# A change to a kernel

A Trainium2 kernel in Tile. Each change is traced through the code before it is run; then its result is given, and at the end why.

## The inputs

From the reference program:

~~~python
D_MODEL = 1024
BATCH = 1
SEQ = 512
DEPTH = 2
MIX_WIDTH = D_MODEL // 2
N_BRANCH = 3
A_HEAD_DIM = 64
A_HEADS = MIX_WIDTH // A_HEAD_DIM
A_WIDTH = A_HEADS * A_HEAD_DIM
A_RANK_W = 64
A_RANK_A = 64
A_RANK_G = 128
A_GN_EPS = 64e-5
B_KEY_DIM = 128
B_VAL_DIM = 128
B_HEADS = MIX_WIDTH // B_VAL_DIM
B_WIDTH = B_HEADS * B_VAL_DIM
B_CHUNK = 64
C_HEAD_DIM = 64
C_HEADS = MIX_WIDTH // C_HEAD_DIM
C_KV_HEADS = 2
C_WIDTH = C_HEADS * C_HEAD_DIM
IDX_HEADS = 4
IDX_DIM = C_HEAD_DIM
TOPK_MAX = 256
Q_BLOCK = 128
ROPE_THETA = 10000.0
D_FF = 2816
CONV_WIDTH = 3
NORM_EPS = 1e-6
A_COLS = 3 * A_WIDTH + A_RANK_W + A_RANK_A + A_RANK_G
B_COLS = 4 * B_WIDTH
C_COLS = C_WIDTH + 2 * C_KV_HEADS * C_HEAD_DIM + IDX_HEADS * IDX_DIM + IDX_DIM + IDX_HEADS
GATE_COLS = N_BRANCH * D_MODEL
IN_COLS = A_COLS + B_COLS + C_COLS + GATE_COLS
kernel_name = 'hybrid_rwkv7_hgrn2_dsa_block'
F32 = jnp.float32
_drawn_inputs = setup_inputs
def setup_inputs(seed: int = 0) -> dict:
    key = jax.random.key(seed)
    ks = iter(jax.random.split(key, 32))
    def nrm(shape, scale):
        return jax.random.normal(next(ks), shape, F32) * scale
    def uni(shape, lo, hi):
        return jax.random.uniform(next(ks), shape, F32, lo, hi)
    f2 = 2 * D_FF
    return {
        'x': nrm((BATCH, SEQ, D_MODEL), 1.0),
        'norm_mix_g': 1.0 + nrm((DEPTH, D_MODEL), 0.02),
        'w_in': nrm((DEPTH, D_MODEL, IN_COLS), D_MODEL ** -0.5),
        'a_mu': uni((DEPTH, A_COLS), 0.0, 1.0),
        'a_w0': uni((DEPTH, A_WIDTH), -5.0, 0.0),
        'a_w_up': nrm((DEPTH, A_RANK_W, A_WIDTH), 0.5 * A_RANK_W ** -0.5),
        'a_a0': nrm((DEPTH, A_WIDTH), 0.5),
        'a_a_up': nrm((DEPTH, A_RANK_A, A_WIDTH), 0.5 * A_RANK_A ** -0.5),
        'a_g_up': nrm((DEPTH, A_RANK_G, A_WIDTH), A_RANK_G ** -0.5),
        'a_k_k': 0.85 + nrm((DEPTH, A_WIDTH), 0.05),
        'a_k_a': 1.0 + nrm((DEPTH, A_WIDTH), 0.05),
        'a_r_k': nrm((DEPTH, A_HEADS, A_HEAD_DIM), 0.1),
        'a_gn_g': 1.0 + nrm((DEPTH, A_WIDTH), 0.02),
        'a_gn_b': nrm((DEPTH, A_WIDTH), 0.02),
        'b_lb_logits': nrm((DEPTH, B_HEADS * B_KEY_DIM), 1.0),
        'b_gn_g': 1.0 + nrm((DEPTH, B_WIDTH), 0.02),
        'w_branch': nrm((DEPTH, N_BRANCH, MIX_WIDTH, D_MODEL), MIX_WIDTH ** -0.5),
        'w_o': nrm((DEPTH, D_MODEL, D_MODEL), D_MODEL ** -0.5),
        'norm_ffn_g': 1.0 + nrm((DEPTH, D_MODEL), 0.02),
        'w_up': nrm((DEPTH, D_MODEL, f2), D_MODEL ** -0.5),
        'conv_w': nrm((DEPTH, CONV_WIDTH, f2), CONV_WIDTH ** -0.5),
        'conv_b': nrm((DEPTH, f2), 0.02),
        'w_down': nrm((DEPTH, D_FF, D_MODEL), D_FF ** -0.5),
        'norm_final_g': 1.0 + nrm((D_MODEL,), 0.02),
    }
def setup_inputs(seed=0):
    import zlib
    import numpy as np
    out = dict(_drawn_inputs(seed))
    spreads = {}
    factors = {'a_w_up': 3.794,
     'a_k_k': 3.387,
     'a_gn_g': 5.715,
     'a_gn_b': 5.148,
     'b_gn_g': 5.258,
     'norm_final_g': 8.461,
     'norm_ffn_g': 5.02,
     'conv_b': 4.824}
    for name, (base, spread) in spreads.items():
        noise = np.random.default_rng([zlib.crc32(name.encode()), seed]).standard_normal(out[name].shape)
        drawn = base * np.exp(spread * noise) if base else spread * noise
        out[name] = __import__('jax').numpy.asarray(drawn.astype(out[name].dtype))
    for name, factor in factors.items():
        out[name] = (out[name] * factor).astype(out[name].dtype)
    return out
~~~

## The kernel

This version passes the check below. Parts that the changes do not touch are left out, as marked.

~~~python
import math
from contextlib import ExitStack, contextmanager
import numpy as np
import concourse.bass as bass
import concourse.tile as tile
from concourse import mybir
from concourse._compat import with_exitstack
F32 = mybir.dt.float32
F32R = mybir.dt.float32r
I32 = mybir.dt.int32
AF = mybir.ActivationFunctionType
ALU = mybir.AluOpType
PSUM = bass.MemoryType.PSUM
P = 128
D = 1024
T = 512
KT = D // P
DEPTH = 2
MW = 512
D_FF = 2816
NF = D_FF // P
A0, B0, C0, G0 = 0, 1792, 3840, 4932
NORM_EPS = 1e-6
A_GN_EPS = 64e-5
CH = 64
NCH = T // CH
NEG = -1e30
FILL = -3e38
SENT = -3.3e38
TOPK = 128
NT, NRAW, NHL, NRT = 46, 3, 5, 3
class Meter:
    def __init__(self, engine):
        self.engine, self.t, self.slack = engine, 0.0, 0.0
    def matmul(self, out, lhsT, rhs, **kw):
        m, n = (math.prod(a.shape[1:]) for a in (lhsT, rhs))
        if rhs.dtype == F32R:
            cost = max(n, 256) / 2400
        else:
            cost = max(n / 600, 0.2 if m > 64 else 0.025)
        self.t += cost
        self.slack += cost * max(0.0, 1.0 - lhsT.shape[0] * m / 8192)
        return self.engine.matmul(out, lhsT, rhs, **kw)
    def transpose(self, *args, **kw):
        self.t += 0.11
        return self.engine.transpose(*args, **kw)
# ... lines 47 to 50 left out
    def step(gen):
        t0, s0 = meter.t, meter.slack
        try:
            wait = next(gen)
        except StopIteration:
            wait = None
        return meter.t - t0, meter.slack - s0, wait
# ... lines 58 to 93 left out
BURST = 0.3
def shape_constants():
    p = np.arange(P)
    cols, parts = {}, []
    def add(name, a):
        a = np.ascontiguousarray(a, np.float32).reshape(P, -1)
        cols[name] = (sum(x.shape[1] for x in parts), a.shape[1])
        parts.append(a)
# ... lines 102 to 123 left out
    rope = np.stack([cos[p % 32], np.where(p[:, None] % 64 < 32, -1.0, 1.0) * sin[p % 32]])
    return np.concatenate(parts, 1), cols, np.ascontiguousarray(rope, np.float32)
CONST, CCOL, ROPE = shape_constants()
CHEAD = CCOL["headsum"][0]
VEC, CONV = {}, 4 * 2 * NF
def _vec_cols():
    at = 0
    for name, n in (("norm_mix_g", 8), ("a_mu", 14), ("a_w0", 4), ("a_a0", 4), ("a_k_k", 4), ("a_k_a", 4),
                    ("a_r_k", 4), ("a_gn_g", 4), ("a_gn_b", 4), ("lb0", 4), ("lb1", 4), ("b_gn_g", 4),
                    ("norm_ffn_g", 8), ("norm_final_g", 8)):
        VEC[name] = (at, n)
        at += n
    return at
NVEC = _vec_cols()
def lay_vectors(g):
    cols = []
    for lay in range(DEPTH):
        rows = {"lb0": g["b_lb_logits"][0], "lb1": g["b_lb_logits"][lay], "norm_final_g": g["norm_final_g"]}
        for name in VEC:
            v = rows[name] if name in rows else g[name][lay]
            cols.append(v.reshape(-1, P).T)
        for j in range(3):
            cols.append(g["conv_w"][lay, j].reshape(-1, P).T)
        cols.append(g["conv_b"][lay].reshape(-1, P).T)
    return np.ascontiguousarray(np.concatenate(cols, 1))
@with_exitstack
def tile_hybrid_trunk(ctx: ExitStack, tc: tile.TileContext, x, vectors, w_in, a_w_up, a_a_up, a_g_up, w_branch, w_o,
# ... lines 151 to 153 left out
    cp = ctx.enter_context(tc.tile_pool(name="cp", bufs=1))
    hp = ctx.enter_context(tc.tile_pool(name="hp", bufs=1))
    wp = ctx.enter_context(tc.tile_pool(name="wp", bufs=2))
    mm = ctx.enter_context(tc.tile_pool(name="mm", bufs=2, space=PSUM))
    lx = [ctx.enter_context(tc.tile_pool(name=f"lx{i}", bufs=3, space=PSUM)) for i in range(2)]
# ... lines 159 to 161 left out
    def prio(kind):
        at[now[-1]] = tc.cur_priority
        now.append(kind)
        tc.cur_priority = at[kind]
        try:
            yield
        finally:
            at[now.pop()] = tc.cur_priority
            tc.cur_priority = at[now[-1]]
    def bank():
        return mm.tile([P, T], F32, name="acc")
    def lane_bank(i):
        return lambda: lx[i].tile([P, T], F32, name=f"lane{i}")
    mbank = lane_bank(0)
    headsel = None
    def tap(name, ap, lo=None):
        if taps and name in taps:
            nc.sync.dma_start(taps[name], ap)
    cst = cp.tile([P, CONST.shape[1]], F32, name="cst")
    vct = cp.tile([P, vectors.shape[1]], F32, name="vct")
    act.dma_start(vct, vectors)
    act.dma_start(cst[:, :CHEAD], consts[:, :CHEAD])
    def cc(name):
        o, n = CCOL[name]
        return cst[:, o:o + n]
# ... lines 187 to 189 left out
    mk = cp.tile([P, 5, 32], I32, name="upmask")
    def row_tiles(tag, dt=F32):
        return [hp.tile([P, T], dt, name=f"{tag}{k}") for k in range(KT)]
# ... lines 193 to 196 left out
    pbd = [cp.tile([P, 4, P], F32, name=f"pbd{i}") for i in range(2)]
    for t_ in pbd:
        pool.memset(t_, 0.0)
    def rsqrt(y, t, x):
        dve.tensor_scalar(y.bitcast(I32), x.bitcast(I32), 1, None, op0=ALU.logical_shift_right)
        dve.tensor_scalar(y.bitcast(I32), y.bitcast(I32), -1, 0x5f3759df, op0=ALU.mult, op1=ALU.add)
        for _ in range(3):
            dve.tensor_mul(t, y, y)
            dve.scalar_tensor_tensor(t, t, -0.5, x, op0=ALU.mult, op1=ALU.mult)
            dve.scalar_tensor_tensor(y, t, 1.5, y, op0=ALU.add, op1=ALU.mult)
    def group_sums(ps, sq, sel, n):
        for w in range(4):
            pe.matmul(ps[:, n * w:n * w + n], sq[:, w * P:(w + 1) * P], sel, start=True, stop=True)
    def spread(ps, y, n):
        m = P // n
        for w in range(4):
            for i in range(n):
                pe.matmul(ps[m * i:m * i + m, w * P:(w + 1) * P], y[:, n * w + i:n * w + i + 1].to_broadcast([P, m]),
                          ident, start=True, stop=True)
    def split(hi, lo, src, eng=None):
        act.copy(hi, src)
        (eng or pool).tensor_sub(lo, src, hi.bitcast(F32))
    ahead = []
    def wload(src):
        if ahead:
            return ahead.pop(0)
        kk, n = src.shape[0] // P, src.shape[1]
        per = max(512 // n, 1)
        parts = []
        with prio("feed"):
            raw = wp.tile([P, 1024], F32, name="wraw", bufs=NRAW)
            vr = raw[:, :kk * n].rearrange("p (k n) -> p k n", n=n)
            nc.sync.dma_start(vr, src.rearrange("(k p) n -> p k n", p=P))
            for k0 in range(0, kk, per):
                k1 = min(k0 + per, kk)
                hi = wp.tile([P, 512], F32R, name="whi", bufs=NHL)
                lo = wp.tile([P, 512], F32R, name="wlo", bufs=NHL)
                vh, vl = (t_[:, :(k1 - k0) * n].rearrange("p (k n) -> p k n", n=n) for t_ in (hi, lo))
                split(vh, vl, vr[:, k0:k1])
                parts += [(vh[:, k], vl[:, k]) for k in range(k1 - k0)]
        return parts
    def big(ps, src, xh, xl, k0=0, first=True, last=True, c0=0, w=None):
        w = w or wload(src)
        n = ps.shape[0]
        for k, (wh, wl) in enumerate(w):
            pe.matmul(ps, wh[:, c0:c0 + n], xh[k0 + k], start=first and k == 0, stop=False)
            pe.matmul(ps, wh[:, c0:c0 + n], xl[k0 + k], start=False, stop=False)
            pe.matmul(ps, wl[:, c0:c0 + n], xh[k0 + k], start=False, stop=last and k == len(w) - 1)
            yield 0.0
    vecs = []
    for lay in range(depth):
        o = lay * (NVEC + CONV)
        vecs.append((vct[:, o:o + NVEC], vct[:, o + NVEC:o + NVEC + CONV].rearrange("p (a b) -> p a b", a=4),
                     cp.tile([P, 64], F32, name=f"vex{lay}")))
    def col(lay, name, i=0):
        o, _ = VEC[name]
        return vecs[lay][0][:, o + i:o + i + 1]
    EX = {}
# ... lines 255 to 257 left out
    def ex(lay, name, i=0):
        o, _ = EX[name]
        return vecs[lay][2][:, o + i:o + i + 1]
    def derive(lay):
        v, _, e = vecs[lay]
        def vv(name):
            o, n = VEC[name]
            return v[:, o:o + n]
        def ee(name):
            o, n = EX[name]
            return e[:, o:o + n]
# ... lines 269 to 274 left out
        if lay > 0:
            d = cp.tile([P, 12], F32, name=f"lbt{lay}")
# ... lines 277 to 284 left out
    for lay in range(depth):
        derive(lay)
    class Norm:
        def __init__(self, pool_, lay, name, hh=None, hl=None):
            self.pool, self.lay, self.name, self.hh, self.hl = pool_, lay, name, hh, hl
            self.acc = pool_.tile([P, T], F32, name="nacc", bufs=1)
        def take(self, k):
            g = col(self.lay, self.name, k)
            act.activation(self.hh[k], h[k], AF.Copy, scale=g)
            dve.scalar_tensor_tensor(self.hl[k], h[k], g, self.hh[k].bitcast(F32), op0=ALU.mult, op1=ALU.subtract)
            self.square(k)
        def square(self, k):
            if k == 0:
                act.activation(self.acc, h[k], AF.Square)
            else:
                sq = self.pool.tile([P, T], F32, name="nsq", bufs=2)
                act.activation(sq, h[k], AF.Square)
                dve.tensor_add(self.acc, self.acc, sq)
        def rows(self):
            rb = cp.tile([P, T], F32, name="nrb")
            ss = mbank()
            group_sums(ss, self.acc, ones[:, 0:1], 1)
            st = self.pool.tile([P, 12], F32, name="nst", bufs=1)
            ms, tt, y1 = (st[:, 4 * i:4 * i + 4] for i in range(3))
            dve.tensor_scalar(ms, ss[:, 0:4], 1.0 / D, NORM_EPS, op0=ALU.mult, op1=ALU.add)
            rsqrt(y1, tt, ms)
            ps = mbank()
            spread(ps, y1, 1)
            dve.tensor_copy(rb, ps)
            self.rb = rb
        def scaled(self, k, u):
            dve.scalar_tensor_tensor(u, h[k], col(self.lay, self.name, k), self.rb, op0=ALU.mult, op1=ALU.mult)
    feed = dict(left=0, src=None, rb=None, tmp=None, then=None, side=None, bank=None)
    def late_bank():
        n = [0]
        def take():
            n[0] += 1
            return bank() if n[0] < 3 else lane_bank(1)()
        return take
    def gates(lay, n, dst):
        g0 = G0 + n * D
        for d in range(KT):
            ps = bank()
            yield from big(ps, w_in[lay, :, g0 + d * P:g0 + d * P + P], uh, ul)
            t_ = rp.tile([P, T], F32, name="rt", bufs=NRT)
            with prio("feed"):
                act.activation(t_, ps, AF.Tanh, scale=0.5)
            act.dma_start(dst[d], t_)
    def merge(lay, n, ys, th, mg, done=None):
# ... lines 334 to 337 left out
        for half in range(4):
            w = wload(w_branch[lay, n, :, half * 256:(half + 1) * 256])
            for j in range(2):
                d = half * 2 + j
                t_ = mg[d] if n == 2 else rp.tile([P, T], F32, name="rt", bufs=NRT)
# ... lines 343 to 352 left out
                with prio("feed"):
# ... lines 354 to 356 left out
                    if done:
                        done(d)
    def project(src, use):
        nonlocal uh, ul
        late = feed["left"] > 0
        ps = feed["bank"]() if late else bank()
        n = src.shape[1]
        ps = ps if n == P else ps[:n]
        if late:
            yield from big(ps, src, *feed["src"])
            feed["left"] -= 1
        else:
            yield from big(ps, src, uh, ul)
        with prio("feed"):
            if late:
                t_ = feed["tmp"]()
                dve.tensor_mul(t_, ps, feed["rb"])
                ps = t_
            r = use(ps)
        if late:
            feed["side"](feed["left"])
            if feed["left"] == 0:
                uh, ul = feed["then"]()
        return r
    def project_c(lay, st):
        hs = row_tiles("h", F32R)
        st.update(q=hs, kh=[t2(f"kh{i}", F32R) for i in range(2)], kl=[t2(f"kl{i}", F32R) for i in range(2)],
                  qi=[t2(f"ci{i}") for i in range(2)], kid=t2("cki"), vn=t2("cvn"),
                  win=mp.tile([P, 4, 4], F32, name="win"))
        cos, sin = t2("cos"), t2("sin")
        act.dma_start(cos, rope_cs[0])
        act.dma_start(sin, rope_cs[1])
        kid, win = st["kid"], st["win"]
        every, lo_, hi_ = slice(0, P), slice(0, 64), slice(64, P)
        c0 = C0
        def rope(ps, n, outs):
            ts = rp.tile([P, T], F32, name="rt", bufs=NRT)
            act.copy(ts[:n], ps[:n])
            tw = rp.tile([P, T], F32, name="rt", bufs=NRT)
            for b in range(n // 32):
                act.dma_start(tw[32 * (b ^ 1):32 * (b ^ 1) + 32], ts[32 * b:32 * b + 32])
            a = rp.tile([P, T], F32, name="ra")
            pool.tensor_mul(a[:n], ts[:n], cos[:n])
            dve.tensor_mul(tw[:n], tw[:n], sin[:n])
            for dst, r in outs:
                dve.tensor_add(dst, a[r], tw[r])
        def keys(ps):
            kd = [t2("kd") for _ in range(2)]
            rope(ps, P, [(kd[0][0:64], lo_), (kd[0][64:P], lo_), (kd[1][0:64], hi_), (kd[1][64:P], hi_)])
            for i in range(2):
                split(st["kh"][i], st["kl"][i], kd[i])
        def queries(j):
            def use(ps):
                qf = t2("qf")
                rope(ps, P, [(qf, every)])
                a, b = st["q"][2 * j], st["q"][2 * j + 1]
                act.copy(a[lo_], qf[lo_])
                pool.tensor_sub(a[hi_], qf[lo_], a[lo_].bitcast(F32))
                act.copy(b[hi_], qf[hi_])
                pool.tensor_sub(b[lo_], qf[hi_], b[hi_].bitcast(F32))
            return use
        def index_keys(ps):
            act.activation(wis[64:68], ps[64:68], AF.Copy, scale=0.0625)
            rope(ps, 64, [(kid[0:64], lo_), (kid[64:P], lo_)])
        wis, vt = t2("wis"), t2("vt")
        def cols(o, n=P):
            return w_in[lay, :, c0 + o:c0 + o + n]
        for j in range(2):
            yield from project(cols(768 + P * j), lambda ps: rope(ps, P, [(st["qi"][j], every)]))
        yield from project(cols(1024, 68), index_keys)
        yield from project(cols(640), lambda ps: act.copy(vt, ps))
        pw = bank()
        for tb in range(4):
            pe.transpose(pw[:, 4 * tb:4 * tb + 4], wis[64:68, tb * P:(tb + 1) * P], ident[64:68, 64:68])
        with prio("feed"):
            dve.tensor_copy(win, pw[:, 0:16].rearrange("p (b c) -> p b c", b=4))
        yield 0.0
        yield from project(cols(512), keys)
        pv = bank()
        for tb in range(4):
            pe.transpose(pv[:, tb * P:(tb + 1) * P], vt[:, tb * P:(tb + 1) * P], ident)
        with prio("feed"):
            dve.tensor_copy(st["vn"], pv)
        yield 0.0
        for j in range(4):
            yield from project(cols(P * j), queries(j))
    def select(st, tb, cbank):
        qi, kid, win = st["qi"], st["kid"], st["win"]
        S = P * (tb + 1)
        sc = t2("sc")
        for ih in range(4):
            b = 64 * (ih % 2)
            ps = cbank()
            pe.matmul(ps[:, :S], qi[ih // 2][b:b + 64, tb * P:(tb + 1) * P], kid[b:b + 64, :S], start=True, stop=True)
            rl = t2("rl")
            act.activation(rl[:, :S], ps[:, :S], AF.Relu)
            wc = win[:, tb, ih:ih + 1]
            if ih == 0:
                dve.tensor_scalar_mul(sc[:, :S], rl[:, :S], wc)
            else:
                dve.scalar_tensor_tensor(sc[:, :S], rl[:, :S], wc, sc[:, :S], op0=ALU.mult, op1=ALU.add)
            yield 0.8
        dve.tensor_add(sc[:, S - P:S], sc[:, S - P:S], cc("causal_fill"))
        m8 = mp.tile([P, 8], F32, name="m8")
        for _ in range(TOPK // 8):
            dve.max(m8, sc[:, :S])
            dve.match_replace(sc[:, :S], m8, sc[:, :S], SENT)
            yield S * 2.1e-3 + 0.3
        dve.tensor_scalar(sc[:, :S], sc[:, :S], SENT, NEG, op0=ALU.not_equal, op1=ALU.mult)
        st["bias", tb] = sc
    def attend(st, tb, lbank, y):
        q, kh, kl = st["q"], st["kh"], st["kl"]
        vn = st["vn"].rearrange("p (b c) -> p b c", b=4)
        if tb == 0:
            y.update({i: t2(f"yc{i}") for i in range(4)})
        bias = st["bias", tb] if tb else cc("causal_neg")
        S = P * (tb + 1)
        c_ = slice(tb * P, (tb + 1) * P)
        for kv in range(2):
            pr = [t2("pr") for g in range(4)]
            for g in range(4):
                hd = 4 * kv + g
# ... lines 479 to 482 left out
                st_ = mp.tile([P, 4], F32, name="cst", bufs=4)
# ... lines 484 to 493 left out
            def values(sb):
                for par in range(2):
                    pe.matmul(yp[64 * par:64 * par + 64, :256], vn[:, sb, kv * 64:kv * 64 + 64],
                              pts[sb][:, par * 256:par * 256 + 256], start=(sb == 0), stop=(sb == tb))
            for sb in range(tb + 1):
                pt = lbank()
                for g in range(4):
                    pe.transpose(pt[:, ((g % 2) * 2 + g // 2) * P:((g % 2) * 2 + g // 2 + 1) * P],
                                 pr[g][:, sb * P:(sb + 1) * P], ident)
                pts.append(t2("pts"))
                act.copy(pts[sb], pt)
                yield 0.4
                if sb:
                    values(sb - 1)
                    yield 0.3
            yield 0.6
            values(tb)
            for i in range(2):
                act.copy(y[2 * kv + i][:, c_], yp[:, i * P:(i + 1) * P])
        if tb == 3:
            tap("yc", y[0])
        yield 0.5
    DC = -math.exp(-0.5)
    def shift_mix(lay, mt, dst):
        def use(ps):
            act.activation(dst, ps, AF.Copy, scale=ex(lay, "omu", mt))
            dve.scalar_tensor_tensor(dst[:, 1:], ps[:, :T - 1], col(lay, "a_mu", mt), dst[:, 1:], op0=ALU.mult,
                                     op1=ALU.add)
        return use
    def common_a(lay, st):
        wa, gd = t2("wa"), t2("gd")
        for j, dst in enumerate((wa, gd)):
            yield from project(w_in[lay, :, A0 + 1536 + P * j:A0 + 1664 + P * j], shift_mix(lay, 12 + j, dst))
        act.activation(wa[0:64], wa[0:64], AF.Tanh)
        act.activation(gd, gd, AF.Tanh, scale=0.5)
        dve.tensor_scalar(gd, gd, 0.5, 0.5, op0=ALU.mult, op1=ALU.add)
        st["com"] = (wa, gd)
    def project_a(lay, pr, st):
        ts = []
        for i, nm in enumerate("rkv"):
            c0 = A0 + 512 * i + P * pr
            ts.append(t2(f"a{nm}"))
            yield from project(w_in[lay, :, c0:c0 + P], shift_mix(lay, 4 * i + pr, ts[-1]))
        st["rkv", pr] = ts
    def pair_a(lay, pr, st, lane, mbank, y):
        s2 = t2
        cbank = mbank
        r, k, v = st["rkv", pr]
        wa, gd = st["com"]
        c_ = slice(pr * P, (pr + 1) * P)
        wup = mp.tile([P, 2, P], F32, name="wug", bufs=2)
        with prio("feed"):
            act.dma_start(wup[0:64, 0], a_w_up[lay, :, c_])
            act.dma_start(wup[64:P, 0], a_a_up[lay, :, c_])
            act.dma_start(wup[:, 1], a_g_up[lay, :, c_])
        def ch(t):
            return t.rearrange("p (c t) -> p c t", t=CH)
        zw = mbank()
        pe.matmul(zw, wup[0:64, 0], wa[0:64], start=True, stop=True)
        ld = s2("ld")
        act.activation(ld, zw, AF.Tanh, bias=ex(lay, "w0h", pr), scale=0.5)
        dve.tensor_scalar(ld, ld, 0.5 * DC, 0.5 * DC, op0=ALU.mult, op1=ALU.add)
        cum = s2("cum")
        reset = s2("reset")
        pool.memset(reset, 1.0)
        pool.memset(ch(reset)[:, :, 0:1], 0.0)
        dve.tensor_tensor_scan(cum, reset, ld, 0.0, ALU.mult, ALU.add)
        za = mbank()
        pe.matmul(za, wup[64:P, 0], wa[64:P], start=True, stop=True)
        th = s2("ath")
        act.activation(th, za, AF.Tanh, bias=ex(lay, "a0h", pr), scale=0.5)
        gam = mp.tile([P, NCH, CH + 1], F32, name=f"gam{lane}")
        pool.memset(gam[:, :, 0:1], 1.0)
        act.activation(gam[:, :, 1:], ch(cum), AF.Exp)
        ig = s2("ig")
        act.activation(ig, cum, AF.Exp, scale=-1.0)
        yield 0.7
        sq = s2("asq")
        act.activation(sq, k, AF.Square, scale=col(lay, "a_k_k", pr))
        ks = mbank()
        group_sums(ks, sq, headsel, 2)
        rs = mp.tile([P, 24], F32, name=f"ars{lane}")
# ... lines 576 to 579 left out
        spread(kb, rs[:, 8:16], 2)
        kkn = s2("kkn")
        dve.scalar_tensor_tensor(kkn, k, col(lay, "a_k_k", pr), kb, op0=ALU.mult, op1=ALU.mult)
        km = s2("km")
        dve.tensor_scalar(km, th, ex(lay, "kah", pr), ex(lay, "okah", pr), op0=ALU.mult, op1=ALU.add)
        dve.tensor_mul(km, km, k)
        dve.tensor_scalar(th, th, 0.5, 0.5, op0=ALU.mult, op1=ALU.add)
        yield 3.0
        AR = [s2("AR").rearrange("p (c a t) -> p c a t", a=2, t=CH) for _ in range(2)]
        BK = [s2("BK").rearrange("p (c a t) -> p c a t", a=2, t=CH) for _ in range(2)]
# ... lines 590 to 600 left out
        def AR_(rows, c):
            return AR[c // 4][rows, c % 4]
        def BK_(rows, c):
            return BK[c // 4][rows, c % 4]
        def pack(name, n):
            p_ = s2(name).rearrange("p (n c t) -> p n c t", n=2, t=32)
            return [p_[:, i] for i in range(n)]
        (N, U), (Tt, X) = pack("NU", 2), pack("TX", 2)
        L21 = mp.tile([P, NCH, 32], F32, name=f"L21{lane}")
        def half_bank():
            return mbank()[:, :P].rearrange("p (c t) -> p c t", t=32)
        def bc(name):
            return cc(name).unsqueeze(1).to_broadcast([P, 4, 32])
        def quad(fn, n):
            for c in range(4):
                for q in range(4):
                    fn(c, q, slice(32 * q, 32 * q + 32))
                if c % 2:
                    yield n if c == 3 else 0.0
        def sub(q):
            return slice(64 * (q // 2), 64 * (q // 2) + 64), slice(32 * (q % 2), 32 * (q % 2) + 32)
# ... lines 622 to 624 left out
            def f(c, q, o):
                rows, sb = sub(q)
                pe.matmul(pn[o, c], BK[g][rows, c, 0, sb], AR[g][rows, c, 0, sb], start=True, stop=True,
                          tile_position=(rows.start, o.start))
# ... lines 629 to 645 left out
        VV = [s2("VV").rearrange("p (c d) -> p c d", c=4) for _ in range(2)]
        BKn = [s2("BKn").rearrange("p (c d) -> p c d", c=4) for _ in range(2)]
        for g in range(2):
            pv = cbank()
            for c in range(4):
                pe.matmul(pv[64:P, c * P:(c + 1) * P], v[:, (4 * g + c) * CH:(4 * g + c + 1) * CH], cc("center"),
                          start=True, stop=True)
            act.copy(VV[g][64:P], pv[64:P].rearrange("p (c d) -> p c d", c=4))
            pb = cbank()
            for c in range(4):
                pe.transpose(pb[:, c * P:(c + 1) * P], BK[g][:, c].rearrange("p a t -> p (a t)"), ident)
            act.copy(BKn[g], pb.rearrange("p (c d) -> p c d", c=4))
            yield 0.2
        Gs = [[s2("Gs").rearrange("p (c d) -> p c d", c=4) for _ in range(2)] for _ in range(2)]
        gmask = cc("gmask").unsqueeze(1).to_broadcast([P, 4, P])
        for hd in range(2):
            rows = slice(64 * hd, 64 * hd + 64)
            for g in range(2):
                pg = cbank()
                for c in range(4):
                    pe.matmul(pg[:, c * P:(c + 1) * P], BK[g][rows, c].rearrange("p a t -> p (a t)"),
                              AR[g][rows, c].rearrange("p a t -> p (a t)"), start=True, stop=True)
                dve.tensor_mul(Gs[hd][g], pg.rearrange("p (c d) -> p c d", c=4), gmask)
                yield 0.2
        bv = s2("bv")
        dve.scalar_tensor_tensor(bv, r, col(lay, "a_r_k", pr), km, op0=ALU.mult, op1=ALU.mult)
        def late_parts():
            bs = cbank()
            pe.matmul(bs, cc("headsum"), bv, start=True, stop=True)
            dve.tensor_mul(bv, bs, v)
            yield
            pk = cbank()
            for c in range(NCH):
                for hd in range(2):
                    rows = slice(64 * hd, 64 * hd + 64)
                    pe.matmul(pk[rows, c * CH:(c + 1) * CH], Gs[hd][c // 4][64:P, c % 4, 0:64],
                              VV[c // 4][64:P, c % 4, rows], start=True, stop=True)
            act.copy(LV, ch(pk))
            yield
        LV = s2("LV").rearrange("p (c t) -> p c t", t=CH)
        parts = late_parts()
        for m in (2, 4, 8, 16):
            for g in range(2):
                cg = slice(4 * g, 4 * g + 4)
                px = half_bank()
                yield from quad(lambda c, q, o: pe.matmul(px[o, c], N[o, 4 * g + c], Tt[o, 4 * g + c], start=True,
                                                          stop=True, tile_position=(o.start, o.start)), 0.3 * g)
                dve.tensor_mul(X[:, cg], px, bc(f"low{m}"))
            for g in range(2):
                cg = slice(4 * g, 4 * g + 4)
                pt = half_bank()
                yield from quad(lambda c, q, o: pe.matmul(pt[o, c], U[o, 4 * g + c], X[o, 4 * g + c], start=True,
                                                          stop=True, tile_position=(o.start, o.start)), 0.6 * g)
                dve.tensor_add(Tt[:, cg], Tt[:, cg], pt)
# ... lines 700 to 724 left out
        SS = s2("SS").rearrange("p (c t) -> p c t", t=CH)
        for c in range(NCH):
# ... lines 727 to 730 left out
            else:
# ... lines 732 to 735 left out
                p1s = mp.tile([P, CH], F32, name=f"p1s{lane}")
# ... lines 737 to 747 left out
            if c < NCH - 1:
# ... lines 749 to 755 left out
                else:
                    Sg = mp.tile([P, CH], F32, name=f"Sg{lane}")
# ... lines 758 to 760 left out
        Y = [mbank()[:, :256].rearrange("p (b d) -> p b d", d=64) for _ in range(2)]
        for c in range(NCH):
            o = slice(64 * (c % 2), 64 * (c % 2) + 64)
            for hd in range(2):
                rows = slice(64 * hd, 64 * hd + 64)
                if c > 0:
                    pe.matmul(Y[hd][o, c // 2], AR_(rows, c)[:, 1], SS[rows, c], start=True, stop=False)
                pe.matmul(Y[hd][o, c // 2], Gs[hd][c // 4][:, c % 4, 64:P], VV[c // 4][:, c % 4, rows], start=c == 0,
                          stop=True)
            if c % 2:
                yield 0.0 if c < 7 else 4.5
        rs = mp.tile([P, 24], F32, name=f"ars{lane}")
        sq = s2("asq").rearrange("p (h b d) -> p h b d", h=2, d=64)
        yn = s2("yn").rearrange("p (b d) -> p b d", d=P)
        for hd in range(2):
            act.activation(sq[:, hd], Y[hd], AF.Square)
# ... lines 777 to 783 left out
        for b in range(4):
            pe.transpose(yp[:, b * P:(b + 1) * P], yn[:, b], ident)
        yt = s2("yt")
        dve.tensor_scalar(yt, yp, col(lay, "a_gn_g", pr), col(lay, "a_gn_b", pr), op0=ALU.mult, op1=ALU.add)
        pool.tensor_add(yt, yt, bv)
        gps = mbank()
        pe.matmul(gps, wup[:, 1], gd, start=True, stop=True)
        dve.tensor_mul(yt, yt, gps)
        act.dma_start(y[pr], yt)
        tap(f"ya{pr}", yt)
        yield 0.5
    def project_b(lay, hd, st):
        def cols(i):
            return w_in[lay, :, B0 + 512 * i + P * hd:B0 + 512 * i + P * hd + P]
        q, g, vi = t2("bq"), t2("bg"), t2("bvi")
        F, k = t2("bF"), t2("bk")
        def silu(ps):
            act.activation(g, ps, AF.Tanh, scale=0.5)
            dve.scalar_tensor_tensor(g, g, 1.0, ps, op0=ALU.add, op1=ALU.mult)
        def values(ps):
            act.copy(vt, ps)
        vt = t2("vt")
        yield from project(cols(2), values)
        yield from project(cols(1), lambda ps: gate_b(lay, hd, ps, F, k))
        yield from project(cols(0), lambda ps: act.copy(q, ps))
        pv = bank()
        for tb in range(4):
            pe.transpose(pv[:, tb * P:(tb + 1) * P], vt[:, tb * P:(tb + 1) * P], ident)
        with prio("feed"):
            dve.tensor_copy(vi, pv)
        yield 0.0
        yield from project(cols(3), silu)
        st["b", hd] = (q, F, k, g, vi.rearrange("p (b c) -> p b c", b=4))
    def gate_b(lay, hd, ps, F, k):
        sp = rp.tile([P, T], F32, name="ra")
# ... lines 819 to 821 left out
        dve.scalar_tensor_tensor(F, ps, 0.0, sp, op0=ALU.min, op1=ALU.subtract)
        dve.scalar_tensor_tensor(k, ps, 0.0, sp, op0=ALU.max, op1=ALU.add)
# ... lines 824 to 832 left out
    def head_b(lay, hd, st, lane, mbank, y):
        q, F, k, g, vi = st["b", hd]
        s2, cbank = t2, mbank
        pb = pbd[lane]
        def acc32(lhs, rhs):
            ps = mbank()
            for w in range(16):
                o = slice(32 * (w % 4), 32 * (w % 4) + 32)
                pe.matmul(ps[o, 32 * (w // 4):32 * (w // 4) + 32], lhs[:, 32 * w:32 * w + 32],
                          rhs[:, 32 * w:32 * w + 32], start=True, stop=True, tile_position=(0, o.start))
            return ps[:, :P].rearrange("p (w t) -> p w t", t=32)
        d32 = mp.tile([P, 4, 32], F32, name=f"d32{lane}")
        dve.tensor_mul(d32, acc32(k, q), cc("eye32").unsqueeze(1).to_broadcast([P, 4, 32]))
        off1 = off2 = None
        for lv in range(9):
            m = 1 << lv
            nb = T // (2 * m)
            def lu(t):
                tv = t.rearrange("p (b u m) -> p b u m", u=2, m=m)
                return tv[:, :, 0], tv[:, :, 1]
# ... lines 853 to 856 left out
            X, E = s2("bX"), s2("bE")
# ... lines 858 to 904 left out
        ops = cbank()
        def pv(w, sb, scores, first=False, last=False):
            pe.matmul(ops[:, w * P:(w + 1) * P], scores, vi[:, sb], start=first, stop=last)
        for w in range(4):
# ... lines 909 to 916 left out
        rs = mp.tile([P, 12], F32, name=f"brs{lane}")
# ... lines 918 to 932 left out
    def ffn_up(lay, fw, hh, hl, hidden):
        cw = vecs[lay][1]
        def conv(ps, j):
            c = fw.tile([P, T], F32, name="fc", bufs=6)
            act.activation(c, ps, AF.Identity, bias=cw[:, 3, j:j + 1], scale=cw[:, 2, j:j + 1])
            dve.scalar_tensor_tensor(c[:, 1:], ps[:, :T - 1], cw[:, 1, j:j + 1], c[:, 1:], op0=ALU.mult, op1=ALU.add)
            dve.scalar_tensor_tensor(c[:, 2:], ps[:, :T - 2], cw[:, 0, j:j + 1], c[:, 2:], op0=ALU.mult, op1=ALU.add)
            return c
        for jb in range(NF):
            cg = drain(project(w_up[lay, :, jb * P:jb * P + P], lambda ps: conv(ps, jb)))
            act.activation(cg, cg, AF.Silu)
            o = D_FF + jb * P
            cv = drain(project(w_up[lay, :, o:o + P], lambda ps: conv(ps, NF + jb)))
            dve.tensor_mul(cv, cv, cg)
            hh[jb], hl[jb] = hidden(jb)
            split(hh[jb], hl[jb], cv)
    def ffn_down(lay, hh, hl, done):
        for d in range(KT):
            ps = bank()
            for k0, k1 in ((0, 8), (8, 16), (16, NF)):
                drain(big(ps, w_down[lay, k0 * P:k1 * P, d * P:d * P + P], hh, hl, k0=k0, first=k0 == 0,
                          last=k1 == NF))
            dve.tensor_add(h[d], h[d], ps)
            done(d)
    headsel = cc("headsum").rearrange("p (h d) -> p h d", h=2)[:, :, 0]
    def drain(gen):
        while True:
            try:
                next(gen)
            except StopIteration as e:
                return e.value
    def tapped(name):
        if taps and lay == 0 and name in taps:
            for k in range(KT):
                nc.sync.dma_start(taps[name][:, k], h[k])
    uh, ul = row_tiles("uh", F32R), row_tiles("ul", F32R)
    with tc.tile_pool(name="n0", bufs=1) as n0:
# ... lines 970 to 973 left out
            nrm = Norm(n0, 0, "norm_mix_g", uh, ul)
            for k in range(KT):
                nrm.take(k)
            nrm.rows()
            ahead += [first, wload(w_in[0, :, A0 + 1536 + P:A0 + 1536 + 2 * P])]
            nc.sync.dma_start(cst[:, CHEAD:], consts[:, CHEAD:])
        for i, m in enumerate((1, 2, 4, 8, 16)):
            dve.tensor_copy(mk[:, i], cc(f"up{m}"))
            upmask[m] = mk[:, i]
    for lay in range(depth):
        with ExitStack() as ls:
            mp = ls.enter_context(tc.tile_pool(name="mp", bufs=1))
            rp = ls.enter_context(tc.tile_pool(name="rp", bufs=1))
            def t2(name, dt=F32):
                return mp.tile([P, T], dt, name=name, tag="t", bufs=NT)
            for k in range(KT):
                act.dma_start(hold[k], h[k])
            us = [t2("us") for _ in range(KT)]
            def side(left, us=us):
                for k in {4: range(0, 2), 3: range(2, 4), 2: range(4, 6), 1: range(6, 8)}.get(left, ()):
                    nrm.scaled(k, us[k])
            def resplit(us=us):
                a, b = row_tiles("uh", F32R), row_tiles("ul", F32R)
                for k in range(KT):
                    split(a[k], b[k], us[k], dve)
                return a, b
            feed.update(left=5, src=(uh, ul), rb=nrm.rb, tmp=lambda: t2("late"), then=resplit, side=side,
                        bank=late_bank())
            st, ys = {}, {0: y_out[0], 1: y_out[1], 2: {}}
            mg = []
            def pair_tiles():
                return [t2(f"yh{i}", F32R) for i in range(4)], [t2(f"yl{i}", F32R) for i in range(4)]
            def ysplit(n):
                def make():
                    yh, yl = pair_tiles()
                    for i in range(4):
                        y = ys[n][i]
                        if n < 2:
                            y = t2("yr")
                            act.dma_start(y, ys[n][i])
                        split(yh[i], yl[i], y)
                    return yh, yl
                return make
            def halve(k):
                if k == 0:
                    st["m"] = row_tiles("uh", F32R), row_tiles("ul", F32R)
                mh, ml = (t_[k] for t_ in st["m"])
                act.activation(mh, mg[k], AF.Copy, scale=0.5)
                dve.scalar_tensor_tensor(ml, mg[k], 0.5, mh.bitcast(F32), op0=ALU.mult, op1=ALU.subtract)
# ... lines 1023 to 1043 left out
        with ExitStack() as fs:
            fb = fs.enter_context(tc.tile_pool(name="fb", bufs=1))
            fw = fs.enter_context(tc.tile_pool(name="fw", bufs=2))
            def hidden(j):
                return fb.tile([P, T], F32R, name=f"hh{j}"), fb.tile([P, T], F32R, name=f"hl{j}")
# ... lines 1049 to 1062 left out
            def side(left):
                for k in {3: range(0, 2), 2: range(2, 5), 1: range(5, 8)}.get(left, ()):
                    u = fw.tile([P, T], F32, name="fu", bufs=2)
                    nrm.scaled(k, u)
                    split(uh[k], ul[k], u)
            feed.update(left=4, src=(gh, gl), rb=nrm.rb, tmp=lambda: fw.tile([P, T], F32, name="fc", bufs=6),
# ... lines 1069 to 1081 left out
    with tc.tile_pool(name="op", bufs=1) as op:
        for k in range(KT):
            u = op.tile([P, T], F32, name=f"o{k}")
            nrm.scaled(k, u)
            (nc.sync if k % 2 else act).dma_start(out[k], u)
_INS = ["x", "vectors", "w_in", "a_w_up", "a_a_up", "a_g_up", "w_branch", "w_o", "w_up", "w_down", "consts", "rope"]
def layouts(inputs):
    g = {name: np.asarray(a) for name, a in inputs.items()}
    g["x"] = np.ascontiguousarray(g["x"][0].T).reshape(KT, P, T)
    g["vectors"] = lay_vectors(g)
    g["consts"], g["rope"] = CONST, ROPE
    return {name: np.ascontiguousarray(g[name]) for name in _INS}
def kernel(**inputs):
# ... lines 1095 to 1098 left out
    for name, a in layouts(inputs).items():
        arrays[f"in_{name}_dram"] = a
        args.append(nc.dram_tensor(f"in_{name}_dram", a.shape, mybir.dt.from_np(a.dtype), kind="ExternalInput").ap())
    args.append(nc.dram_tensor("out_dram", (KT, P, T), F32, kind="ExternalOutput").ap())
# ... lines 1103 to 1107 left out
~~~

## The check

Each version is built for the chip and then run in the instruction-level simulator with its race detector on. The run must end, and the outputs must be finite and agree with the reference within bounds. A version can fail by a data race, a semaphore race, a deadlock, NaN or inf, wrong values, a read of memory that it has not written, or a refusal by the build. The simulator fills memory that was never written with NaN and refuses most reads of bytes that still belong to an earlier tile. Tile gives a tile its slot at its first write; tiles of one tag take their slots in the order in which the code first writes them, while other ready work may be reordered; a deadlock over slots is found when the kernel is built.

## Change 1, to the kernel above

~~~diff
--- before.py
+++ after.py
@@ -28,7 +28,7 @@
 FILL = -3e38
 SENT = -3.3e38
 TOPK = 128
-NT, NRAW, NHL, NRT = 46, 3, 5, 3
+NT, NRAW, NHL, NRT = 40, 3, 5, 3
 class Meter:
     def __init__(self, engine):
         self.engine, self.t, self.slack = engine, 0.0, 0.0
@@ -381,12 +381,12 @@
     def project_c(lay, st):
         hs = row_tiles("h", F32R)
         st.update(q=hs, kh=[t2(f"kh{i}", F32R) for i in range(2)], kl=[t2(f"kl{i}", F32R) for i in range(2)],
-                  qi=[t2(f"ci{i}") for i in range(2)], kid=t2("cki"), vn=t2("cvn"),
+                  qi=[t2(f"ci{i}", F32R) for i in range(4)], kih=t2("kih", F32R), kil=t2("kil", F32R), vn=t2("cvn"),
                   win=mp.tile([P, 4, 4], F32, name="win"))
         cos, sin = t2("cos"), t2("sin")
         act.dma_start(cos, rope_cs[0])
         act.dma_start(sin, rope_cs[1])
-        kid, win = st["kid"], st["win"]
+        win = st["win"]
         every, lo_, hi_ = slice(0, P), slice(0, 64), slice(64, P)
         c0 = C0
         def rope(ps, n, outs):
@@ -405,11 +405,11 @@
             rope(ps, P, [(kd[0][0:64], lo_), (kd[0][64:P], lo_), (kd[1][0:64], hi_), (kd[1][64:P], hi_)])
             for i in range(2):
                 split(st["kh"][i], st["kl"][i], kd[i])
-        def queries(j):
+        def queries(dst, j):
             def use(ps):
                 qf = t2("qf")
                 rope(ps, P, [(qf, every)])
-                a, b = st["q"][2 * j], st["q"][2 * j + 1]
+                a, b = st[dst][2 * j], st[dst][2 * j + 1]
                 act.copy(a[lo_], qf[lo_])
                 pool.tensor_sub(a[hi_], qf[lo_], a[lo_].bitcast(F32))
                 act.copy(b[hi_], qf[hi_])
@@ -417,12 +417,14 @@
             return use
         def index_keys(ps):
             act.activation(wis[64:68], ps[64:68], AF.Copy, scale=0.0625)
+            kid = t2("cki")
             rope(ps, 64, [(kid[0:64], lo_), (kid[64:P], lo_)])
+            split(st["kih"], st["kil"], kid)
         wis, vt = t2("wis"), t2("vt")
         def cols(o, n=P):
             return w_in[lay, :, c0 + o:c0 + o + n]
         for j in range(2):
-            yield from project(cols(768 + P * j), lambda ps: rope(ps, P, [(st["qi"][j], every)]))
+            yield from project(cols(768 + P * j), queries("qi", j))
         yield from project(cols(1024, 68), index_keys)
         yield from project(cols(640), lambda ps: act.copy(vt, ps))
         pw = bank()
@@ -439,15 +441,17 @@
             dve.tensor_copy(st["vn"], pv)
         yield 0.0
         for j in range(4):
-            yield from project(cols(P * j), queries(j))
+            yield from project(cols(P * j), queries("q", j))
     def select(st, tb, cbank):
-        qi, kid, win = st["qi"], st["kid"], st["win"]
+        qi, kih, kil, win = st["qi"], st["kih"], st["kil"], st["win"]
+        c_ = slice(tb * P, (tb + 1) * P)
         S = P * (tb + 1)
         sc = t2("sc")
         for ih in range(4):
             b = 64 * (ih % 2)
             ps = cbank()
-            pe.matmul(ps[:, :S], qi[ih // 2][b:b + 64, tb * P:(tb + 1) * P], kid[b:b + 64, :S], start=True, stop=True)
+            pe.matmul(ps[:, :S], qi[ih][:, c_], kih[:, :S], start=True, stop=False)
+            pe.matmul(ps[:, :S], qi[ih][b:b + 64, c_], kil[b:b + 64, :S], start=False, stop=True)
             rl = t2("rl")
             act.activation(rl[:, :S], ps[:, :S], AF.Relu)
             wc = win[:, tb, ih:ih + 1]
@@ -522,12 +526,18 @@
         return use
     def common_a(lay, st):
         wa, gd = t2("wa"), t2("gd")
+        ws, as_, gh, gl = (t2(n, F32R) for n in ("ws", "as", "gh", "gl"))
         for j, dst in enumerate((wa, gd)):
             yield from project(w_in[lay, :, A0 + 1536 + P * j:A0 + 1664 + P * j], shift_mix(lay, 12 + j, dst))
         act.activation(wa[0:64], wa[0:64], AF.Tanh)
         act.activation(gd, gd, AF.Tanh, scale=0.5)
         dve.tensor_scalar(gd, gd, 0.5, 0.5, op0=ALU.mult, op1=ALU.add)
-        st["com"] = (wa, gd)
+        split(gh, gl, gd)
+        act.copy(ws[0:64], wa[0:64])
+        pool.tensor_sub(ws[64:P], wa[0:64], ws[0:64].bitcast(F32))
+        act.copy(as_[64:P], wa[64:P])
+        pool.tensor_sub(as_[0:64], wa[64:P], as_[64:P].bitcast(F32))
+        st["com"] = (ws, as_, gh, gl)
     def project_a(lay, pr, st):
         ts = []
         for i, nm in enumerate("rkv"):
@@ -539,17 +549,21 @@
         s2 = t2
         cbank = mbank
         r, k, v = st["rkv", pr]
-        wa, gd = st["com"]
+        ws, as_, gh, gl = st["com"]
         c_ = slice(pr * P, (pr + 1) * P)
-        wup = mp.tile([P, 2, P], F32, name="wug", bufs=2)
+        wup = mp.tile([P, 3, P], F32, name="wug")
+        wuh, wul = mp.tile([P, 3, P], F32R, name="wuh", bufs=2), mp.tile([P, 3, P], F32R, name="wul", bufs=2)
         with prio("feed"):
-            act.dma_start(wup[0:64, 0], a_w_up[lay, :, c_])
-            act.dma_start(wup[64:P, 0], a_a_up[lay, :, c_])
-            act.dma_start(wup[:, 1], a_g_up[lay, :, c_])
+            for i, w in enumerate((a_w_up, a_a_up)):
+                act.dma_start(wup[0:64, i], w[lay, :, c_])
+                act.dma_start(wup[64:P, i], w[lay, :, c_])
+            act.dma_start(wup[:, 2], a_g_up[lay, :, c_])
+            split(wuh, wul, wup)
         def ch(t):
             return t.rearrange("p (c t) -> p c t", t=CH)
         zw = mbank()
-        pe.matmul(zw, wup[0:64, 0], wa[0:64], start=True, stop=True)
+        pe.matmul(zw, wuh[:, 0], ws, start=True, stop=False)
+        pe.matmul(zw, wul[0:64, 0], ws[0:64], start=False, stop=True)
         ld = s2("ld")
         act.activation(ld, zw, AF.Tanh, bias=ex(lay, "w0h", pr), scale=0.5)
         dve.tensor_scalar(ld, ld, 0.5 * DC, 0.5 * DC, op0=ALU.mult, op1=ALU.add)
@@ -559,7 +573,8 @@
         pool.memset(ch(reset)[:, :, 0:1], 0.0)
         dve.tensor_tensor_scan(cum, reset, ld, 0.0, ALU.mult, ALU.add)
         za = mbank()
-        pe.matmul(za, wup[64:P, 0], wa[64:P], start=True, stop=True)
+        pe.matmul(za, wuh[:, 1], as_, start=True, stop=False)
+        pe.matmul(za, wul[64:P, 1], as_[64:P], start=False, stop=True)
         th = s2("ath")
         act.activation(th, za, AF.Tanh, bias=ex(lay, "a0h", pr), scale=0.5)
         gam = mp.tile([P, NCH, CH + 1], F32, name=f"gam{lane}")
@@ -669,9 +684,12 @@
                 yield 0.2
         bv = s2("bv")
         dve.scalar_tensor_tensor(bv, r, col(lay, "a_r_k", pr), km, op0=ALU.mult, op1=ALU.mult)
+        bvh, bvl = s2("bvh", F32R), s2("bvl", F32R)
+        split(bvh, bvl, bv)
         def late_parts():
             bs = cbank()
-            pe.matmul(bs, cc("headsum"), bv, start=True, stop=True)
+            pe.matmul(bs, headsum, bvh, start=True, stop=False)
+            pe.matmul(bs, headsum, bvl, start=False, stop=True)
             dve.tensor_mul(bv, bs, v)
             yield
             pk = cbank()
@@ -787,7 +805,9 @@
         dve.tensor_scalar(yt, yp, col(lay, "a_gn_g", pr), col(lay, "a_gn_b", pr), op0=ALU.mult, op1=ALU.add)
         pool.tensor_add(yt, yt, bv)
         gps = mbank()
-        pe.matmul(gps, wup[:, 1], gd, start=True, stop=True)
+        pe.matmul(gps, wuh[:, 2], gh, start=True, stop=False)
+        pe.matmul(gps, wuh[:, 2], gl, start=False, stop=False)
+        pe.matmul(gps, wul[:, 2], gh, start=False, stop=True)
         dve.tensor_mul(yt, yt, gps)
         act.dma_start(y[pr], yt)
         tap(f"ya{pr}", yt)
@@ -954,6 +974,8 @@
                           last=k1 == NF))
             dve.tensor_add(h[d], h[d], ps)
             done(d)
+    headsum = cp.tile([P, P], F32R, name="hsum")
+    act.copy(headsum, cc("headsum"))
     headsel = cc("headsum").rearrange("p (h d) -> p h d", h=2)[:, :, 0]
     def drain(gen):
         while True:
~~~

### Trace

1. The diff, hunk by hunk.
- `NT` goes 46 to 40: tag "t" in `mp`, 2048 bytes a slot.
- `project_c`: `qi` becomes four F32R tiles, `kid` leaves `st`, and `kih`/`kil` (tag "t", F32R) enter it.
- `queries(dst, j)` writes `st[dst][2j]` and `st[dst][2j+1]`.
- `index_keys` takes a local `kid` and splits it.
- The index query loop calls `queries("qi", j)`; the main loop calls `queries("q", j)`.
- `select`: two F32R matmuls per head in one `cbank()` bank.
- `common_a`: new `ws`, `as_`, `gh`, `gl`, with copies and subtractions that cross halves.
- `pair_a`: `wup` is `[P,3,P]` with one buffer; `wuh`/`wul` have two each; five DMAs and a split.
- `zw`, `za`: two matmuls each; `gps`: three.
- `bv` is split to `bvh`/`bvl`; `bs` takes two matmuls against `headsum`.
- Setup: `headsum`, F32R `[P,P]` in `cp`, filled from `cc("headsum")`.

2. Space. Tag "t" shrinks by 6 × 2048 = 12288 bytes. `wug` goes from 2 × 1024 to 1 × 1536 bytes, down 512. `wuh` and `wul` add 4 × 1536 = 6144. `hsum` adds 512. The net is 6144 bytes less in this phase. In the FFN phase `mp` is closed and only `hsum`'s 512 bytes are added to `cp`; that phase's full total cannot be formed from the printed lines, and the growth is small.

3. Index scores. For j = 0, `a = qi[0]` holds the high part of head 0 in rows 0:64 and its residue in 64:128; `b = qi[1]` holds the high part of head 1 in 64:128 and its residue in 0:64. `rope(ps, 64, [(kid[0:64], lo_), (kid[64:P], lo_)])` puts the same key in both halves, so `kih` and `kil` are duplicated as well. For ih = 0, b = 0: the K = 128 product gives high·kih + residue·kih, and rows 0:64 with `kil` give high·kil. For ih = 1, b = 64: rows 64:128 of `qi[1]` are the high part, so this is right too. For ih = 3, `qi[3]` comes from j = 1 with b = 64. At tb = 3, S = 512 fills one 2 KiB bank exactly. `start=True` falls on the first matmul over the same region and `start=False` on the second, so the accumulation rule of the Trainium skill's page on PSUM is met.

4. Does anything still read `st["kid"]`? The printed reader is `select`, which now takes `kih` and `kil`. `attend` is partly left out, but its printed head reads `q`, `kh`, `kl` and `vn`. No stale name shows.

5. `common_a`. `act.copy(ws[0:64], wa[0:64])` follows the tanh over `wa[0:64]`; the Pool subtraction then writes `ws[64:P]`. For `as_`, the high part is in 64:128 and the residue in 0:64. Both tiles are written over all 128 rows before `pe.matmul(zw, wuh[:, 0], ws, ...)`. Every operand of the subtractions lies in SBUF, so the Pool engine's ban on PSUM is respected. The local `gh`, `gl` do not touch the FFN names of the same spelling.

6. `wup`. For i = 0 and 1, the 64-row weight goes to rows 0:64 and to 64:128; slot 2 takes the 128-row gate weight. All 3 × 128 columns are written before `split(wuh, wul, wup)`. `zw` = wh·(high + residue) + wl·high; `za` takes `wul[64:P, 1]` with `as_[64:P]`, the high part, so it matches. `gps` has the three product terms and one `start`. `wug` with one buffer is last read by the split, so a second pair waits only for that split and not for a whole pair.

7. Slots of tag "t". Do 40 suffice? At the end of the `Gs` stage one A pair holds about AR 2, BK 2, NU 1, TX 1, VV 2, BKn 2, Gs 4, bv/bvh/bvl 3, LV 1, v 1: 19, plus 4 common tiles. The B head holds 5 plus scratch. The way lanes overlap lies in `interleave` and in lines left out, so the peak cannot be formed. A build-time deadlock is possible, and no printed line shows one.

8. `headsum`. Who writes `cst`'s columns for it before the copy? The early load is `act.dma_start(cst[:, :CHEAD], consts[:, :CHEAD])`, and `CHEAD = CCOL["headsum"][0]` is the first column of "headsum". The early load therefore stops exactly one column short of it. The rest comes from `nc.sync.dma_start(cst[:, CHEAD:], consts[:, CHEAD:])`, which stands after `nrm.rows()` inside the `n0` block.

9. Where does the new copy stand? `act.copy(headsum, cc("headsum"))` comes just before `headsel = ...`, above `uh, ul = row_tiles(...)` and above the `n0` block. In traced order the copy reads columns CHEAD to CHEAD+127, and only later does the DMA write them. The dependency tracker makes a read depend on writes traced earlier; against a later DMA it yields a write-after-read edge, which holds the DMA behind the copy. No schedule can therefore bring the data in before the read.

10. Does the old neighbour `headsel` suffer the same? It builds only a view; its read is in `group_sums(ks, sq, headsel, 2)` inside `pair_a`, traced after the late DMA. The old `pe.matmul(bs, cc("headsum"), bv, ...)` was also traced after it. The new copy is the one that moves the read to setup. Could omitted lines 187-189 load the columns? The printed late DMA loads this same range, so it would be redundant; nothing printed writes it earlier.

11. `bs` itself is sound in form: headsum·bvh + headsum·bvl in one bank, both operands F32R. Its stationary operand would hold whatever the early copy read, which is NaN fill in the simulator.

12. Weighing. The split arithmetic and the accumulation flags close. The reduced slot count remains an unproven deadlock risk, which would be met at the build. The read of `cst[:, CHEAD:CHEAD+128]` before its only printed writer is certain on every schedule, and it comes in the setup, before any layer work. The forecast is a read of memory never written.

Verdict before the run: it reads memory that it has not written, or goes out of bounds (chance of passing: 5 in 100).

### Result

The version read memory that it had not written, or went out of bounds.

~~~text
RuntimeError: Attempt to read data for sbuf tensor cst_73 (id: 6) accessed memory that's uninitialized
~~~

## Trying a fix

Steps 8 and 9 found it: `cst_73 (id: 6)` is the tile `cst`, and `act.copy(headsum, cc("headsum"))` reads its unloaded columns from `CHEAD`. The copy must be traced after the late load, so it moves directly below the block that issues it.

~~~diff
--- before.py
+++ after.py
@@ -976,5 +976,4 @@
             done(d)
     headsum = cp.tile([P, P], F32R, name="hsum")
-    act.copy(headsum, cc("headsum"))
     headsel = cc("headsum").rearrange("p (h d) -> p h d", h=2)[:, :, 0]
     def drain(gen):
@@ -1000,4 +999,5 @@
             ahead += [first, wload(w_in[0, :, A0 + 1536 + P:A0 + 1536 + 2 * P])]
             nc.sync.dma_start(cst[:, CHEAD:], consts[:, CHEAD:])
+        act.copy(headsum, cc("headsum"))
         for i, m in enumerate((1, 2, 4, 8, 16)):
             dve.tensor_copy(mk[:, i], cc(f"up{m}"))
~~~

The copy now depends on the DMA that fills `cst[:, CHEAD:]`, and it still precedes both matmuls that use `headsum`. The patch adds no tile and no byte. What the first fault may have hidden is the cut of `NT` from 46 to 40, whose peak cannot be counted from the printed lines, and the numerical bounds of the split products. The split terms and the `start` flags close on paper, so a pass is more likely than not. Chance of passing: 74 in 100.

The patched version passed the check.

The run confirms that reading the columns after the late load removes the unwritten read, and that 40 slots build and run without a deadlock. The first fault could not have hidden such a deadlock, as the try supposed: a deadlock over slots is found at the build, and the first version had already been built with 40 slots when the simulator refused the read. The outputs also stayed within bounds, though no hunk was tested alone and the patched version was not run on a chip. The patch cures the fault: the added wait is the data dependency itself. No part of the change is given up, and the printed lines show no second place to mend.

## Why change 1 failed

Tile orders a read after the writes traced before it, while a write traced later to the same bytes waits for the read. The rule comes from the code's order and Tile's tracking. Before the change, `headsel` was only a view in setup, and the reads in `group_sums` and `late_parts` came after the load. The fault is real on hardware too: the copy would take whatever bytes those SBUF columns held, and `headsum` would carry them into both `bs` matmuls.

The trace in hindsight. Steps 8 and 9 decided it, and both hold. The space sum of step 2 recounts to 12288 + 512 - 6144 - 512 = 6144 bytes less, and the slot list of step 7 to 19. Step 7 left the peak open because it rested on the left-out `interleave`; the patched version passed with 40 slots, so the deadlock risk did not come true. Step 10 left omitted lines open; the message shows that they did not fill what was read. The pass supports steps 3, 5 and 6 in the simulator.

To carry over. When a change adds a read of a tile that is filled in pieces, or moves one earlier, find the writes that cover the bytes read and check that they are traced before it. An existing view of the same columns proves nothing about when they are filled.
